# A change to a kernel

A Trainium2 kernel in raw Bass. Each change is traced through the code before it is run; then its result is given, and at the end why.

## The inputs

From the reference program:

~~~python
D_MODEL = 1024
BATCH = 1
SEQ = 256
DEPTH = 1
SSD_INNER = 2 * D_MODEL
SSD_HEAD_DIM = 64
SSD_HEADS = SSD_INNER // SSD_HEAD_DIM
SSD_GROUPS = 8
SSD_HEADS_PER_GROUP = SSD_HEADS // SSD_GROUPS
SSD_STATE = 128
SSD_CONV = 4
SSD_CHUNK = 128
SSD_CONV_DIM = SSD_INNER + 2 * SSD_GROUPS * SSD_STATE
SC_WIDTH = D_MODEL
SC_KERNEL = 3
N_EXPERTS = 64
TOP_K = 8
N_EXPERT_GROUPS = 8
TOPK_EXPERT_GROUPS = 4
D_EXPERT = 256
ROUTED_SCALE = 2.5
MOE_BLOCK = 128
LN_EPS = 1e-5
RMS_EPS = 1e-5
ALPHA = (2.0 * DEPTH) ** 0.25
BETA = (8.0 * DEPTH) ** -0.25
_IN_SIZES = (SSD_INNER, SSD_CONV_DIM, SSD_HEADS, SC_WIDTH, SC_WIDTH, SC_WIDTH, D_MODEL, D_MODEL)
IN_COLS = int(sum(_IN_SIZES))
IN_SPLITS = [int(v) for v in np.cumsum(_IN_SIZES)[:-1]]
DEPTH_2 = 2
HEAD_DIM = 64
FOX_HEADS = 8
FOX_WIDTH = FOX_HEADS * HEAD_DIM
POOL_GROUPS = 4
POOL_WINDOWS = (2, 4, 8, 16)
POOL_WIDTH = D_MODEL - FOX_WIDTH
POOL_GROUP_DIM = POOL_WIDTH // POOL_GROUPS
Q_BLOCK = 128
DECAY_LORA = 64
def setup_inputs(seed=0):
    out = dict(first_inputs(seed))
    for name, value in second_inputs(seed + 1).items():
        if name != "x":
            out[name + "_2"] = value
    return out
def setup_inputs(seed=0):
    import zlib
    import numpy as np
    out = dict(_drawn_inputs(seed))
    spreads = {}
    factors = {'ssd_conv_b': 8.0,
     'ssd_D': 7.569,
     'ssd_norm_w': 2.861,
     'hy_q_gain_2': 4.024,
     'hy_k_gain_2': 4.089,
     'rw_k_k_2': 6.462,
     'rw_ln_b_2': 6.932}
    for name, (base, spread) in spreads.items():
        noise = np.random.default_rng([zlib.crc32(name.encode()), seed]).standard_normal(out[name].shape)
        drawn = base * np.exp(spread * noise) if base else spread * noise
        out[name] = __import__('jax').numpy.asarray(drawn.astype(out[name].dtype))
    for name, factor in factors.items():
        out[name] = (out[name] * factor).astype(out[name].dtype)
    return out
~~~

## The kernel

This version passes the check below. Parts that the changes do not touch are left out, as marked.

~~~python
from contextlib import ExitStack
import concourse.bass as bass
from concourse import mybir
F32 = mybir.dt.float32
F32R = mybir.dt.float32r
I32 = mybir.dt.int32
ALU = mybir.AluOpType
ACT = mybir.ActivationFunctionType
AX_X = mybir.AxisListType.X
P = 128
T = 256
NT = T // P
D = 1024
# ... lines 14 to 21 left out
EXPERTS = 64
# ... lines 23 to 30 left out
CH = 64
# ... lines 32 to 36 left out
SLOTS = 6
TW = 2048
BANKS = 8
R_BUFS = (3, 14)
TILE_STAGES = [("ada1", 8), ("z", 8), ("xbc", 16), ("sc", 12), ("gates", 8), ("sc_out", 4), ("gate1a", 2), ("gate1b", 2),
               ("ssd_out", 8),
               ("w_o", 4), ("ada2", 8), ("gate2a", 2), ("moe", 3), ("gate2b", 2), ("hy_in", 10), ("hy_out", 4),
               ("ffn0", 3 * (D_FF // F_E)), ("rw_r", 4), ("rw_k", 4), ("rw_v", 4), ("rw_o", 4),
               ("ffn1", 3 * (D_FF // F_E))]
UNIT_STAGES = [("ada1", 8), ("h1T", 4), ("z", 8), ("dt", 3), ("xbc", 32), ("sc", 24), ("dec", 2), ("gates", 16), ("xsT", 8),
               ("BT", 2), ("ssd", 64), ("gate1a", 2), ("sc_out", 8), ("gate1b", 2), ("yT", 8), ("ssd_out", 8), ("w_o", 4),
               ("ada2", 8), ("gate2a", 2), ("h2T", 4), ("router", 3), ("gate2b", 2), ("moe", 0), ("a0T", 4), ("f", 3), ("hy_in", 10), ("qkT", 4),
# ... lines 49 to 63 left out
TILES = starts(TILE_STAGES)
UNITS = starts(UNIT_STAGES)
N_TILES = TILES["end"]
EXPERTS_BEFORE = {"moe": 0, "ffn0": 1, "ffn1": 1 + D_FF // F_E}
EXPERTS_OF = {"moe": 1, "ffn0": D_FF // F_E, "ffn1": D_FF // F_E}
SPLIT = ("z", "xbc", "sc", "gates", "ssd_out", "sc_out", "w_o", "moe", "hy_in", "hy_out", "ffn0", "rw_r", "rw_k", "rw_v", "rw_o", "ffn1")
ADA_ROWS = {"ada1": 0, "gate1a": 8, "gate1b": 10, "ada2": 12, "gate2a": 20, "gate2b": 22}
NEXT = {"ffn0": "rw_r"}
FIRST_STEP = starts([("solo", 8), ("mixed", 16), ("narrow", 12)])
FIRST_UNIT = starts([("solo", 8), ("pair", 16), ("quad", 40), ("over", 40)])
STEPS, W_UNITS, OVER = FIRST_STEP["end"], FIRST_UNIT["end"], FIRST_UNIT["end"] - EXPERTS
# ... lines 75 to 81 stand in the diff
def sets_of(i):
    n = ORDER[:i].count(ORDER[i])
    pair, quad, over = (FIRST_UNIT[name] for name in ("pair", "quad", "over"))
    mixed, narrow = FIRST_STEP["narrow"] - FIRST_STEP["mixed"], STEPS - FIRST_STEP["narrow"]
    return {"solo": [n], "mixed": [pair + n, quad + n, over + n],
            "narrow": [quad + mixed + 2 * n, quad + mixed + 2 * n + 1, over + mixed + narrow + n, over + mixed + n]}[ORDER[i]]
def groups_of(i):
    cuts = {"solo": [(0, 0, P)], "mixed": [(0, 0, 32), (0, 32, 64), (1, 64, 96), (2, 96, P)],
            "narrow": [(h, GROUP * h, GROUP * h + GROUP) for h in range(4)]}[ORDER[i]]
    return [(first_of(i) + h, slice(at, end)) for h, at, end in cuts]
FIRSTS = [sum(len(sets_of(n)) for n in range(i)) for i in range(STEPS)]
def first_of(i):
    return FIRSTS[i]
# ... lines 95 to 104 stand in the diff
    order = [("x", 0, 0), ("x", 0, 1)]
    for i in range(STEPS):
        order.append(("gu", i, 0))
# ... lines 108 to 116 left out
def mu(kind, i, n=0):
    return MOE[kind, i, n]
# ... lines 119 to 175 left out
ROUTE = starts([("iota", P), ("row", 16), ("part", 1), ("base", EXPERTS)])
ROWS = P * STEPS
OVER_COL = STEPS - FIRST_STEP["mixed"]
# ... lines 179 to 186 left out
def build(nc, a, out, dbg=None):
    with ExitStack() as ctx:
        ring_at = (nc.sbuf_base + 31) // 32 * 32
        ring = ctx.enter_context(nc.sbuf_tensor("ring", [P, SLOTS, TW], F32))
        ring_lo = nc.alloc_sbuf_tensor_at("ring_lo", [P, SLOTS, TW], F32R, offset=ring_at)
        arena_at = (nc.sbuf_base + 31) // 32 * 32
        arena = ctx.enter_context(nc.sbuf_tensor("arena", [P, 16 * TW], F32))
        arena_r = nc.alloc_sbuf_tensor_at("arena_r", [P, (R_BUFS[1] - R_BUFS[0]) * TW], F32R,
                                          offset=arena_at + R_BUFS[0] * TW * 4)
        last_r = nc.alloc_sbuf_tensor_at("last_r", [P, 2, TW], F32R, offset=arena_at + 14 * TW * 4)
# ... lines 197 to 206 left out
        def sem(name):
            if name not in sems:
                sems[name] = ctx.enter_context(nc.semaphore(name))
            return sems[name]
# ... lines 211 to 249 left out
        def full(eng, stage, i):
            eng.wait_ge(sem(f"ps_full{bank(stage, i)}"), use(stage, i) + 1)
# ... lines 252 to 266 left out
        def loaded(pe, stage, i, rounds=0):
            pe.wait_ge(sem(f"w_loaded{slot(stage, i)}"), ((TILES[stage] + i) // SLOTS + 1 + rounds) * 16)
        def used(mm, stage, i):
            mm.then_inc(sem(f"w_used{slot(stage, i)}"), 1)
        def splits(stage, i, rounds=0):
            s, n = slot(stage, i), i // SLOTS + 1
            for name, width in TILE_STAGES:
                if name == stage:
                    break
                if name in SPLIT:
                    n += sum((TILES[name] + m) % SLOTS == s for m in range(width))
# ... lines 278 to 289 left out
        for s in range(SLOTS):
            sem(f"w_loaded{s}")
            sem(f"w_used{s}")
# ... lines 293 to 311 left out
        b14, b15 = buf(14), buf(15)
        ssdp = b15[:, 0:456]
        rows1 = b15[:, 456:616]
        router_w = b15[:, 616:1128].rearrange("p (k e) -> p k e", e=EXPERTS)
# ... lines 316 to 325 left out
        cb_masked = b15[:, 1128:1384].rearrange("p (s n) -> p s n", s=2)
        y_part = b15[:, 1384:1896].rearrange("p (s n) -> p s n", s=2)
# ... lines 328 to 343 left out
        def routing(name, n):
            return b15[:, 1128 + route_small[name]:1128 + route_small[name] + n]
        key, expert_rows = pairs_of(routing("key", 16)), routing("rows", 192)
        key_gate, pair_no, slot_no = routing("key_gate", 16), routing("pair_no", 16), routing("slot_no", 16)
        key_int, pair_int = routing("key_int", 16).bitcast(I32), routing("pair_int", 16).bitcast(I32)
# ... lines 349 to 360 left out
        route = buf(1)[:, D + 256:D + 256 + ROUTE["end"]]
        table = buf(1)[:, D + 512:2 * D]
# ... lines 363 to 374 stand in the diff
        y_high, y_low = (w.rearrange("p (s n) -> p s n", s=2) for w in (rbuf(3), last_r[:, 1, :]))
        places_of = last_r[:, 0, 1536:2048].rearrange("p (s n) -> p s n", s=2)
        tok_at = table[:, 3 * STEPS + W_UNITS:5 * STEPS + W_UNITS].rearrange("p (t n) -> p t n", t=NT)
# ... lines 378 to 393 left out
        def hi_of(stage, i):
            return w_hi[slot(stage, i)] if stage in ("ffn0", "ffn1") else high3[(TILES[stage] + i) % 3]
# ... lines 396 to 406 left out
        pool_w = b15[:, 256:768].rearrange("p (g n) -> p g n", g=4)
        rows2 = b15[:, 64:200]
# ... lines 409 to 414 left out
        g2a, g2b = b14[:, D:2 * D], b15[0:32, D:2 * D]
# ... lines 416 to 423 left out
        mq = [b.rearrange("p (h s n) -> p h s n", h=8, s=4) for b in (b15, twin[:, 0:TW], spare[:, 1, :], buf(13))]
# ... lines 425 to 440 left out
        def _(sp):
            def tile(n):
                if n >= SLOTS:
                    sp.wait_ge(sem(f"w_used{n % SLOTS}"), n // SLOTS)
                sp.dma_start(ring[:, n % SLOTS, :], a["weights"][n]).then_inc(sem(f"w_loaded{n % SLOTS}"), 16)
            after_moe = TILES["hy_in"]
            for n in range(after_moe):
                tile(n)
            def after_rows(n):
                w = [w for w, s in ring_sets.items() if n % SLOTS in (s, s + 1, s + 2)][0]
                if n % SLOTS == ring_sets[w] + 2:
                    full(sp, "moe", mu("y", last_step(w), 1))
# ... lines 453 to 458 stand in the diff
                tile(n)
            sp.wait_ge(sem("acc_read"), 8)
            sp.dma_start(out[0].rearrange("(t p) n -> p t n", p=P), x).then_inc(sem("out_stored"), 16)
            sp.wait_ge(sem("out_stored"), 16)
            if dbg:
                for i, (name, ap) in enumerate(dbg):
                    src = {"arena": arena[:], "small": small[:]}[name]
                    sp.dma_start(ap, src).then_inc(sem("dbg"), 16)
                    sp.wait_ge(sem("dbg"), 16 * (i + 1))
        @block.gpsimd
        def _(pool):
            def row(dst, src):
                return pool.dma_start(dst, src.to_broadcast([P, src.shape[1]]))
            pool.dma_start(sml("c", 24), a["c"]).then_inc(sem("c_in"), 16)
            pool_step = Steps(pool, "pool_order")
            pool.dma_start(x, a["x"][0].rearrange("(t p) n -> p t n", p=P)).then_inc(sem("x_in"), 16)
# ... lines 475 to 477 left out
            pool.dma_start(b15[:, 616:1128], a["router_w"]).then_inc(sem("params1_in"), 16)
            row(rows1, a["rows1"]).then_inc(sem("params1_in"), 16)
# ... lines 480 to 487 left out
            rest_of_tiles("z", TILES["sc_out"] + 2 - TILES["z"], TILES["xbc"] - TILES["z"])
# ... lines 489 to 526 left out
            row(buf(7), a["ln1"]).then_inc(sem("ln_in"), 16)
            def gather(i):
                if i >= 3:
                    full(pool, "moe", mu("x", i - 3, 1))
                pool.indirect_dma_start(x_rows[i % 3], None, h2_rows,
                                        bass.IndirectOffsetOnAxis(ap=x_at[:, row_of(i):row_of(i) + 1], axis=0),
# ... lines 533 to 582 stand in the diff
            pool.wait_ge(sem("combined"), STEPS)
            pool.dma_start(b15[:, 768:1024], a["f_w"]).then_inc(sem("hy_params_in"), 16)
            row(b15[:, 64:200], a["rows2"]).then_inc(sem("hy_params_in"), 16)
            pool.dma_start(b15[:, 256:768], a["pool_w"]).then_inc(sem("hy_params_in"), 16)
            pool.dma_start(b14, a["bands"]).then_inc(sem("hy_params_in"), 16)
            all_read(pool, "hy_out", 4)
            pool.dma_start(buf(0, 2)[:, 0:KC * 288], a["lora1"]).then_inc(sem("lora_in"), 16)
# ... lines 590 to 596 stand in the diff
            row(buf(6)[:, 0:D], a["rw_kk_ka"][:, D:2 * D]).then_inc(sem("ka_rk_in"), 16)
            row(buf(7)[:, 0:D], a["rw_rk"]).then_inc(sem("ka_rk_in"), 16)
# ... lines 599 to 605 left out
            row(buf(12), a["rw_ln"]).then_inc(sem("rw_ln_in"), 16)
# ... lines 607 to 619 left out
        def _(pe):
# ... lines 621 to 625 left out
            def used_late(stage, i):
                late.append(f"w_used{slot(stage, i)}")
# ... lines 628 to 635 left out
            def product_tok(stage, lhs, unit, tile, ready=None, quarter_ready=None, by_quarter=None):
                for t in range(NT):
                    claim(pe, stage, unit + t)
                for half in range(2):
# ... lines 640 to 643 left out
                    for t in range(NT):
                        for k in range(4 * half, 4 * half + 4):
# ... lines 646 to 649 left out
                            head, mm = three(pb(stage, unit + t), [part[:, k, tokens(t)] for part in lhs], stage,
# ... lines 651 to 728 left out
            def experts(stage):
                before, count = EXPERTS_BEFORE[stage], EXPERTS_OF[stage]
                def gate_up(e, j, rounds, t, warm, turned=None):
                    if warm:
                        pe.wait_ge(sem(f"hid{t}"), before + e)
                    for k in range(KC):
                        if turned and k % 2 == 0:
                            was_read(pe, turned, k // 2)
                        tile = gate_up_tile(j, k // 4)
                        if t == 0 and k % 4 == 0:
                            split(stage, tile, rounds)
                        head, mm = three(ps[:, 5 - t, :], (hT_hi[:, k, tokens(t)], hT_lo[:, k, tokens(t)]),
                                         stage, tile, slice((k % 4) * 512, (k % 4 + 1) * 512), k == 0, k == KC - 1)
                        if k == 0:
                            carry(head)
                        if t == NT - 1 and k == 3:
                            used(mm, stage, tile)
                    mm.then_inc(sem(f"gu_full{t}"), 1)
                    if t == NT - 1:
                        used_late(stage, tile)
# ... lines 749 to 757 left out
                def down(e, tile, rounds, t, first, last):
                    pe.wait_ge(sem(f"hidT{t}"), before + e + 1)
                    if t == 0:
                        split(stage, tile, rounds)
                    for f in range(2):
                        for half in range(2):
                            fs = slice(f * P, (f + 1) * P)
                            head, mm = three(ps[:, 2 * t + half, :], (hidT_hi[:, t, fs], hidT_lo[:, t, fs]), stage, tile,
                                             slice(f * D + half * 512, f * D + half * 512 + 512),
                                             first and f == 0, last and f == 1)
                            if f == 0 and half == 0:
                                carry(head)
                    mm.then_inc(sem(f"down_done{t}"), 1)
                    if t == NT - 1:
                        used_late(stage, tile)
                def step(e, j, rounds=0, first=False, second=False):
                    warm = not first or before > 0
                    gate_up(e, j, rounds, 0, warm, turned=first and TURNED[stage])
                    if not first:
                        turn_hidden(e - 1, 1, warm)
                        down(e - 1, down_tile(j - 1), rounds, 0, second, False)
                    gate_up(e, j, rounds, 1, warm)
                    turn_hidden(e, 0, warm)
                    if not first:
                        down(e - 1, down_tile(j - 1), rounds, 1, second, False)
# ... lines 783 to 790 left out
                if stage == "moe":
# ... lines 792 to 804 left out
                    down(0, 2, 0, 0, True, True)
                    row_table()
                    banks_read((4, 5))
                    down(0, 2, 0, 1, True, True)
# ... lines 809 to 817 left out
                down(count - 1, down_tile(count - 1, True), 0, 0, False, True)
                down(count - 1, down_tile(count - 1, True), 0, 1, False, True)
# ... lines 820 to 867 left out
            def row_table():
                for half in range(2):
                    pe.wait_ge(sem("marks"), 5 + half)
                    mm = slot_table(row_sums, row_mark, range(8 * half, 8 * half + 8))
# ... lines 872 to 878 stand in the diff
                        claim(pe, "moe", mu("x", i, b))
                        for k in range(4):
                            mm = pe.transpose(pb("moe", mu("x", i, b))[:, k * P:(k + 1) * P],
                                              x_rows[i % 3][:, (4 * b + k) * P:(4 * b + k + 1) * P], ident)
                            if k == 0:
                                carry(mm)
# ... lines 885 to 909 stand in the diff
                            for h, (s, at) in enumerate(groups_of(i)):
                                mm = pe.matmul(pb("moe", mu("y", i, n))[at, :], hid_cols[:, i % 2, f, at],
                                               dn_w[s % SETS][:, f * D + n * 512:f * D + n * 512 + 512],
                                               start=(f == 0), stop=(f == 1), skip_group_check=True)
                                if n == f == h == 0:
                                    carry(mm)
                        filled(mm, "moe", mu("y", i, n))
                def combine(i):
# ... lines 918 to 920 left out
                    for t in range(NT):
                        for n in range(2):
                            for part in (y_high, y_low):
                                mm = pe.matmul(ps[:, 2 * t + n, :], places_of[:, i % 2, tokens(t)],
                                               part[:, i % 2, n * 512:(n + 1) * 512], start=False,
# ... lines 926 to 930 left out
                pe.wait_ge(sem("tables"), 3)
                for i in range(STEPS):
                    gate_up(i)
                    if i:
                        down(i - 1)
# ... lines 936 to 940 left out
                down(STEPS - 1)
                combine(STEPS - 2)
                combine(STEPS - 1)
            def partial(stage, u):
                claim(pe, stage, 2 * u)
                dst = pb(stage, 2 * u)
                for k in range(KC):
# ... lines 948 to 955 left out
                    if k == 3:
                        used(mm, stage, 2 * u)
                        for half in range(0 if stage == "ada1" else 2):
                            pe.wait_ge(sem("b_ada_in"), 16)
                            r = ADA_ROWS[stage] + 2 * u + half
                            pe.matmul(dst[32 * half:32 * half + 32, 256 * half:256 * half + 256],
                                      ident[0:24, r:r + 1].to_broadcast([24, 32]), ada_bias, start=False, stop=False,
# ... lines 963 to 1101 left out
            stack("f", b15[:, 768:1024].rearrange("p (k m) -> p k m", m=HEADS), HEADS, (hT_hi, hT_lo), rounded="a0_lo")
            for u in range(5):
                product_tok("hy_in", (hT_hi, hT_lo), 2 * u, 2 * u)
# ... lines 1105 to 1177 left out
                            quarter_ready=lambda q: pe.wait_ge(sem("variant_lo"), q + 1))
            for n, stage in ((1, "rw_k"), (2, "rw_v")):
# ... lines 1180 to 1186 stand in the diff
            small_product("la", 0, pb("la", 0)[64:128, 0:T], [(lora1[:, k, 64:128], variant[0][:, k, :]) for k in range(KC)])
# ... lines 1188 to 1194 stand in the diff
            for i in range(4):
                cols, t = slice(i // 2 * 512, i // 2 * 512 + 512), i % 2
                small_product("w2", i, pb("w2", i), [(lora_wa[0:64, tokens(t)], lora2[0:64, cols])])
# ... lines 1198 to 1204 stand in the diff
                                                     (lora_g2[:, tokens(t)], g2b[:, cols])])
            pe.wait_ge(sem("logw"), 1)
# ... lines 1207 to 1397 left out
        def _(act):
# ... lines 1399 to 1413 left out
            def round_tile(stage, i, rounds=0, turn=False):
                loaded(act, stage, i, rounds)
                s = slot(stage, i)
                if turn or (stage not in ("ffn0", "ffn1", "moe") and i >= 3):
                    act.wait_ge(sem(f"w_used{slot(stage, i - 3)}"), (TILES[stage] + i - 3) // SLOTS + 1)
# ... lines 1419 to 1505 left out
            def routed():
# ... lines 1507 to 1520 left out
                for i in range(STEPS):
# ... lines 1522 to 1524 left out
                    fn(sg_s[:, i % 2, :], pb("moe", mu("gu", i))[:, 0:F_E], ACT.Silu).then_inc(sem("sg_s"), 1)
# ... lines 1526 to 1534 left out
                round_tile("hy_in", 0)
                y_rounded(STEPS - 1)
                round_tile("hy_in", 1)
# ... lines 1538 to 1678 left out
            round_tiles("moe", 0, 1)
# ... lines 1680 to 1684 left out
            round_tile("moe", 2)
# ... lines 1686 to 1698 left out
            round_tile("hy_in", 2)
            stacked_sums("f")
            for t in range(NT):
                round_tile("hy_in", 3 + t)
                root_of_squares(t)
            hy = [q_tok, k_tok, v_tok, og, u_tok]
            for i in range(10):
# ... lines 1706 to 1710 left out
                    round_tile("hy_in", 7)
                    root(32)
                    round_tile("hy_in", 8)
                elif i % 2 == 0 and i:
                    round_ahead("hy_in", i // 2, 10)
                if i == 8:
                    act.wait_ge(sem(f"w_used{slot('hy_in', 7)}"), (TILES["hy_in"] + 7) // SLOTS + 1)
                    round_tile("hy_out", 0)
                    act.wait_ge(sem(f"w_used{slot('hy_in', 8)}"), (TILES["hy_in"] + 8) // SLOTS + 1)
# ... lines 1720 to 1879 left out
        def _(dve):
            step = Steps(dve, "dve_order")
            ts, tt, stt = dve.tensor_scalar, dve.tensor_tensor, dve.scalar_tensor_tensor
            M, A, S = ALU.mult, ALU.add, ALU.subtract
# ... lines 1884 to 1939 left out
            def modulation(stage):
                for u in range(4):
                    part = h_tok[:, :, u // 2 * 512:(u // 2 + 1) * 512]
                    full(dve, stage, 2 * u + 1)
                    mod = rows(pb(stage, 2 * u + 1), NT)
                    if u % 2 == 0:
                        step.read(stt(out=part, in0=mod, scalar=1.0, in1=part, op0=A, op1=M), stage, 2 * u + 1)
                    else:
                        step.read(tt(part, mod, part, A), stage, 2 * u + 1)
# ... lines 1949 to 1952 left out
            def rest_of_tile(stage, i, rounds=0):
                s = slot(stage, i)
                dve.wait_ge(sem(f"w_hi{s}"), splits(stage, i, rounds))
                tt(ring_lo[:, s, :], ring[:, s, :], hi_of(stage, i).bitcast(F32), S).then_inc(sem(f"w_split{s}"), 1)
# ... lines 1957 to 1964 left out
            def hT_parts(stage, gain=None, lo=13):
                for i in range(4):
# ... lines 1967 to 1969 left out
                    for c in range(chunks):
                        if gain is None:
                            at = slice(i * 512, (i + 1) * 512)
                            step.read(tt(rbuf(lo)[:, at], pb(stage, i), rbuf(4)[:, at].bitcast(F32), S), stage, i)
                        else:
                            j = 2 * i + c
                            ins = stt(out=hT_lo[:, j, :], in0=pb(stage, i)[:, c * T:(c + 1) * T],
                                      scalar=gain[:, j:j + 1], in1=hT_hi[:, j, :].bitcast(F32), op0=M, op1=S)
# ... lines 1978 to 1987 left out
            def placed(weigh):
# ... lines 1989 to 1992 left out
                part = route[:, ROUTE["part"]:ROUTE["part"] + 1]
# ... lines 1994 to 2001 left out
                step(tt(number, number, part[0:EXPERTS, :], A))
# ... lines 2003 to 2006 left out
                step(tt(excess, cnt, cap, S))
                step(ts(excess, excess, 1.0 / GROUP, None, M))
                step(ts(steps_over, numbers[:, 0:8], excess, None, ALU.is_lt))
# ... lines 2010 to 2016 stand in the diff
                weigh()
                dve.wait_ge(sem("slots"), 3)
                step(ts(owned, numbers[:, 0:OVER], upto_col, None, ALU.is_ge))
                step(tt(moved, upto_col, extra, S))
                step(ts(moved, moved, float(GROUP), float(ROWS), M, A))
                step(tt(moved, moved, cap, S))
                step(tt(moved, moved, base, S))
# ... lines 2024 to 2026 left out
                step(dve.tensor_copy(expert_rows, expert_sums))
                step(stt(out=w_at[:, EXPERTS:W_UNITS], in0=owner_sums, scalar=float(P),
                         in1=part.to_broadcast([P, OVER]), op0=M, op1=A), "tables")
                base_row, cap_row, moved_row = (rows(expert_rows[:, EXPERTS * v:EXPERTS * (v + 1)], NT) for v in range(3))
# ... lines 2031 to 2037 left out
            def experts(stage):
# ... lines 2039 to 2043 left out
                def hidden(e, t):
                    dve.wait_ge(sem(f"hidT_hi{t}"), before + e + 1)
                    tt(hidT_lo[:, t, :], ps[:, 6 + t, 0:T], hidT_hi[:, t, :].bitcast(F32), S).then_inc(sem(f"hidT{t}"), 1)
# ... lines 2047 to 2077 left out
            dve.wait_ge(sem("x_in"), 16)
# ... lines 2079 to 2095 left out
            def h1_rest(half):
                for c in range(4 * half, 4 * half + 4):
                    hT_hi_seen[0] += 1
                    dve.wait_ge(sem("hT_hi"), hT_hi_seen[0])
                    tt(h1_lo[:, c, :], h1_whole[:, c, :], hT_hi[:, c, :].bitcast(F32), S).then_inc(sem("h1_lo"), 1)
            def z0_rest(k):
# ... lines 2102 to 2106 left out
                tt(ring_lo[:, s, cols], ring[:, s, cols], hi_of("z", 0)[:, cols].bitcast(F32),
                   S).then_inc(sem("z0_split" if k < 3 else f"w_split{s}"), 1)
# ... lines 2109 to 2244 left out
            rest_of_tiles("moe", 0, 1)
# ... lines 2246 to 2277 left out
            rest_of_tile("moe", 2)
# ... lines 2279 to 2325 left out
                read(dve.tensor_copy(x_cols[:, 4:8, :], pb("moe", mu("x", i, 1)).rearrange(
                    "p (k n) -> p k n", n=P)), "moe", mu("x", i, 1))
# ... lines 2328 to 2359 left out
            rest_of_tile("hy_in", 0)
            for stage in ("gate2a", "gate2b"):
                was_read(dve, stage, 1)
            for t in range(NT):
                part = merged_rows[:, t, :]
# ... lines 2365 to 2375 left out
            rest_of_tile("hy_in", 1)
# ... lines 2377 to 2386 left out
            def a0_rest(i):
                for c in range(2 * i, 2 * i + 2):
                    hT_hi_seen[0] += 1
                    dve.wait_ge(sem("hT_hi"), hT_hi_seen[0])
                    tt(hT_lo[:, c, :], a0_whole[:, c, :], hT_hi[:, c, :].bitcast(F32), S).then_inc(sem("a0_lo"), 1)
# ... lines 2392 to 2396 left out
            rest_of_tile("hy_in", 2)
# ... lines 2398 to 2402 left out
                rest_of_tile("hy_in", 3 + t)
# ... lines 2404 to 2423 left out
            rest_of_tile("hy_in", 7)
# ... lines 2425 to 2429 left out
            rest_of_tile("hy_in", 8)
# ... lines 2431 to 2435 left out
            rest_of_tile("hy_in", 9)
# ... lines 2437 to 2463 left out
            step(tt(rbuf(13)[:, 0:D], buf(13)[:, 0:D], rbuf(4)[:, 0:D].bitcast(F32), S), "lo_catT")
            for i in range(2):
                at = slice(D + i * 512, D + (i + 1) * 512)
                dve.wait_ge(sem("hi_catT"), i + 2)
                step.read(tt(rbuf(13)[:, at], pb("attT", i), rbuf(4)[:, at].bitcast(F32), S), "attT", i)
# ... lines 2469 to 2496 left out
            def shift(q):
                c = slice(2 * q, 2 * q + 2)
                was_read(dve, "r0T", q)
                step(tt(shifted[:, c, 1:T], hT[:, c, 0:T - 1], hT[:, c, 1:T], S))
                step(ts(shifted[:, c, 0:1], hT[:, c, 0:1], -1.0, None, M))
            def rest_of_quarter(q):
                dve.wait_ge(sem("variant_hi"), q + 1)
                at = slice(q * 512, (q + 1) * 512)
                step(tt(rbuf(6)[:, at], buf(6)[:, at], rbuf(11)[:, at].bitcast(F32), S), "variant_lo")
# ... lines 2506 to 2510 left out
            def rest_of_variant(n, half):
                dve.wait_ge(sem("variant_hi"), 2 * n + half + 3)
                at = slice(half * D, (half + 1) * D)
                step(tt(rbuf(6 + n % 2)[:, at], buf(6 + n % 2)[:, at], rbuf(11 + n % 2)[:, at].bitcast(F32), S),
# ... lines 2515 to 2524 left out
            for n, m in enumerate((2, 3, 1, 4, 5), 1):
# ... lines 2526 to 2533 left out
                if 1 <= n < 4:
                    rest_ahead("rw_r", 2 * n - 2, 12)
# ... lines 2536 to 2542 stand in the diff
                    step(dve.tensor_reduce(sml("sq", 32), heads(buf(12)), AX_X, A))
                    step(ts(sml("sq", 32), sml("sq", 32), 1e-24, None, ALU.max), "root_asked")
# ... lines 2545 to 2565 left out
            for i in range(4):
                cols, t = slice(i // 2 * 512, i // 2 * 512 + 512), i % 2
                full(dve, "L", i)
                step(tt(a_til[:, t, cols], pb("L", i), logw[:, t, cols], S), "l_before")
# ... lines 2570 to 2580 left out
            step(tt(heads(buf(10)), heads(buf(10)), spread(v_mean, HD), S), "v_centred")
# ... lines 2582 to 2585 left out
            def tile_squares(t):
                step(tt(tile_heads(b15, t), tile_heads(b14, t), tile_heads(b14, t), M))
            def tile_spread(t):
                step(dve.tensor_reduce(sml("sq", 16, 16 * t), tile_heads(b15, t), AX_X, A))
# ... lines 2590 to 2596 left out
            def masked_products(q):
                for i in range(4):
                    full(dve, "rk", rk("ab", q, i))
                    pair = mq[q].rearrange("p (i j) (k s) n -> p i j k (s n)", j=2, k=2)[:, 2 * (i // 2):2 * (i // 2) + 2, i % 2, :, :]
                    read(tt(pair, pb("rk", rk("ab", q, i)).rearrange("p (i k n) -> p i k n", i=2, k=2),
                            rw_mask.unsqueeze(1).unsqueeze(1).to_broadcast([P, 2, 2, 2 * CH]), M), "rk", rk("ab", q, i))
# ... lines 2603 to 2606 left out
            def level(q, lv):
# ... lines 2608 to 2610 left out
                elif lv < 4:
                    if lv == 1:
                        dve.wait_ge(sem("rk_zero"), q + 1)
                    for b in range(2):
                        part = mq[q][:, 4 * b:4 * b + 4, :, :]
                        full(dve, "rk", rk(f"x{lv}", q, b))
                        read(tt(part[:, :, 1:3, :], pb("rk", rk(f"x{lv}", q, b)).rearrange("p (h s n) -> p h s n", h=4, s=2),
                                part.rearrange("p h (u v) n -> p h u v n", u=2)[:, :, :, 0, :], A),
# ... lines 2619 to 2697 left out
def _consts(np):
# ... lines 2699 to 2709 left out
    row, col = j % CH, np.arange(CH)[None, :]
    put("cum", ((j <= s) & same).astype(f))
    put("low", (col < row).astype(f))
    put("rw", np.concatenate([row < col, row <= col], 1).astype(f))
    put("eye", (row == col).astype(f))
# ... lines 2715 to 2724 left out
def _weights(np, v):
    out = np.empty((N_TILES, P, TW), np.float32)
# ... lines 2727 to 2730 left out
    def tok_tiles(w):
        for u in range(w.shape[1] // 512):
            for h in range(2):
                put(w[h * 512:(h + 1) * 512, u * 512:(u + 1) * 512].reshape(4, P, 512).transpose(1, 0, 2).reshape(P, TW))
    def feat_tiles(w):
        for u in range(w.shape[1] // 256):
            put(w[:, u * 256:(u + 1) * 256].reshape(8, P, 256).transpose(1, 0, 2).reshape(P, TW))
    def experts(each):
        waiting = None
        for g, u, d in each:
            tok_tiles(np.concatenate([g, u], 1))
            if waiting is not None:
                put(waiting)
            waiting = d.reshape(2, P, D).transpose(1, 0, 2).reshape(P, TW)
# ... lines 2745 to 2749 left out
    tok_tiles(np.concatenate(halves(0), 1))
# ... lines 2751 to 2758 left out
    for j in range(8):
        put(so[:, j * P:(j + 1) * P].reshape(16, P, P).transpose(1, 0, 2).reshape(P, TW))
    tok_tiles(v["w_o"][0])
    tok_tiles(np.concatenate(halves(3 * D), 1))
# ... lines 2763 to 2778 left out
def _route(np):
# ... lines 2780 to 2782 left out
    for t in range(NT):
        for j in range(8):
            c[:, ROUTE["row"] + 8 * t + j] = 8 * (t * P + p) + j + 1
    c[:, ROUTE["part"]] = p
    for i in range(STEPS):
        for unit, col in {"solo": ((0, 0),), "mixed": ((0, 0), (1, 2 * GROUP)), "narrow": ((0, 0), (1, GROUP))}[ORDER[i]]:
            c[:, ROUTE["base"] + sets_of(i)[unit]] = P * row_of(i) + col
    return c
def kernel(**v):
# ... lines 2792 to 2798 left out
    def ada_rows(b):
        m = b.reshape(2, 3, 2, 512)
        return np.concatenate([part.reshape(-1, 256) for i in range(2)
                               for part in (m[i, 1, 0], m[i, 0, 0], m[i, 1, 1], m[i, 0, 1], m[i, 2])], 0)
    def by_k(w):
        return w.reshape(KC, P, -1).transpose(1, 0, 2).reshape(P, -1)
# ... lines 2805 to 2816 stand in the diff
            v["ssd_conv_w"][0].reshape(4, 32, P).transpose(2, 1, 0).reshape(P, -1), cols(v["ssd_conv_b"]),
            v["sc_conv_w"][0].reshape(3, 8, P).transpose(2, 1, 0).reshape(P, -1), cols(v["ssd_norm_w"])], 1),
        "router_w": by_k(v["router_w"][0]),
        "rows1": np.concatenate([v["ssd_dt_bias"], v["ssd_A_log"], v["ssd_D"], v["router_bias"]], 1),
        "ln1": np.concatenate([v["ln1_g"], v["ln1_b"]], 1), "ln2": np.concatenate([v["ln2_g"], v["ln2_b"]], 1),
        "p2_params": np.concatenate([cols(v["mix_norm_2"]), cols(v["ffn_norm_2"]), cols(v["hy_pool_scale_2"]),
                                     cols(v["rw_mu_2"][0]), cols(v["ln2_g"]), cols(v["ln2_b"])], 1),
        "f_w": by_k(np.pad(hy[:, 4 * FOX_W:4 * FOX_W + FOX_H], ((0, 0), (0, HEADS - FOX_H)))),
        "rows2": np.concatenate([v["hy_f_bias_2"], v["hy_q_gain_2"], v["hy_k_gain_2"]], 1),
        "pool_w": v["hy_pool_w_2"][0].transpose(1, 0, 2).reshape(P, -1),
        "lora1": by_k(np.concatenate([v["rw_w1_2"][0], v["rw_a1_2"][0], v["rw_g1_2"][0]], 1)),
        "lora2": np.concatenate([v["rw_w2_2"][0], v["rw_a2_2"][0]], 0),
        "g2": v["rw_g2_2"][0],
        "rw_w0a0": np.concatenate([v["rw_w0_2"], v["rw_a0_2"]], 1),
        "rw_kk_ka": np.concatenate([v["rw_k_k_2"], v["rw_k_a_2"]], 1),
        "rw_rk": v["rw_r_k_2"].reshape(1, D),
        "rw_ln": np.concatenate([v["rw_ln_w_2"], v["rw_ln_b_2"]], 1),
# ... lines 2834 to 2844 left out
~~~

## The check

Each version is built for the chip and then run in the instruction-level simulator with its race detector on. The run must end, and the outputs must be finite and agree with the reference within bounds. A version can fail by a data race, a semaphore race, a deadlock, NaN or inf, wrong values, a read of memory that it has not written, or a refusal by the build. The simulator fills memory that was never written with NaN and refuses most reads of bytes that still belong to an earlier tile.

## Change 1, to the kernel above

~~~diff
--- before.py
+++ after.py
@@ -75,7 +75,7 @@
 GROUP = 32
 SETS = 6
 AHEAD = 3
-ORDER = [{"S": "solo", "X": "mixed", "Z": "narrow"}[c] for c in "SSZZSZXXXSZXXXXSZZSZZSZXXXXSZXZXXZXX"]
+ORDER = [{"S": "solo", "X": "mixed", "Z": "narrow"}[c] for c in "SSZSZSZXXXXZSZXZXZSZSZXXZXXZSZXXXXXX"]
 UNUSED = float(1 << 20)
 def row_of(i):
     return FIRST_STEP[ORDER[i]] + ORDER[:i].count(ORDER[i])
@@ -95,10 +95,12 @@
 STEP_OF = [i for i in range(STEPS) for _ in sets_of(i)]
 def weights_of(s):
     return sets_of(STEP_OF[s])[s - first_of(STEP_OF[s])]
+def by_sync(s):
+    return weights_of(s) < EXPERTS - 2
 def after_step(i):
     return [s for s in range(SETS, W_UNITS) if STEP_OF[s - SETS] == i]
-def requests(i):
-    return sum(len(sets_of(n)) for n in range(i % AHEAD, i + 1, AHEAD))
+def requests(i, sync):
+    return sum(by_sync(s) == sync for s in range(W_UNITS) if STEP_OF[s] in range(i % AHEAD, i + 1, AHEAD))
 def last_step(w):
     return max(STEP_OF[s] for s in range(w, W_UNITS, SETS))
 def moe_units():
@@ -363,12 +365,11 @@
         gate_tab = table[:, 0:STEPS]
         y_at, x_at = (table[:, STEPS * i:STEPS * (i + 1)].bitcast(I32) for i in (1, 2))
         w_at = table[:, 3 * STEPS:3 * STEPS + W_UNITS].bitcast(I32)
+        w_row = table[:, 5 * STEPS + W_UNITS:5 * STEPS + W_UNITS + EXPERTS].bitcast(I32)
         ring_sets = {2: 3, 5: 0}
         def ring_set(s):
             return ring[:, ring_sets[s]:ring_sets[s] + 2, :].rearrange("p s n -> p (s n)")
         gu_w = [buf(9, 2), buf(7, 2), ring_set(2), spare.rearrange("p s n -> p (s n)"), buf(5, 2), ring_set(5)]
-        def gu_half(s, half):
-            return gu_w[s % SETS][:, half * TW:(half + 1) * TW]
         dn_w = [buf(11), buf(12), ring[:, 5, :], twin[:, 0:TW], buf(13), ring[:, 2, :]]
         x_rows = [buf(4)[:, 0:D], buf(4)[:, D:2 * D], buf(0)[:, 0:D]]
         x_cols = buf(0)[:, D:2 * D].rearrange("p (k n) -> p k n", n=P)
@@ -453,6 +454,46 @@
                 else:
                     full(sp, "moe", mu("gu", last_step(w)))
                 tile(n)
+            def row_of_weights(s):
+                w = weights_of(s)
+                return bass.ds(sp.value_load(w_row[0:1, w:w + 1], min_val=0, max_val=(EXPERTS - 1) * P), P)
+            def gate_up(s):
+                sp.dma_start(gu_w[s % SETS], a["moe_gu"][row_of_weights(s), :]).then_inc(sem(f"gu_in{STEP_OF[s] % AHEAD}"), 16)
+            def down(s):
+                sp.dma_start(dn_w[s % SETS], a["moe_dn"][row_of_weights(s), :]).then_inc(sem(f"dn_in{STEP_OF[s] % AHEAD}"), 16)
+            def weights(s):
+                gate_up(s)
+                down(s)
+            sp.wait_ge(sem("tables"), 1)
+            sp.wait_ge(sem("x1_ready"), 1)
+            for s in (0, 1):
+                if by_sync(s):
+                    weights(s)
+            for s in (3, 4, 5):
+                sp.wait_ge(sem(f"w_used{s}"), (TILES["hy_in"] - 1 - s) // SLOTS + 1)
+            if by_sync(2):
+                weights(2)
+            sp.wait_ge(sem("down_done1"), 1)
+            for s in (1, 2):
+                sp.wait_ge(sem(f"w_used{s}"), (TILES["hy_in"] - 1 - s) // SLOTS + 1)
+            for s in (5, 3):
+                if by_sync(s):
+                    weights(s)
+            sp.wait_ge(sem("tables"), 4)
+            if by_sync(4):
+                weights(4)
+            for i in range(STEPS):
+                mine = [s for s in after_step(i) if by_sync(s)]
+                if mine:
+                    full(sp, "moe", mu("gu", i))
+                for s in mine:
+                    gate_up(s)
+                if i:
+                    mine = [s for s in after_step(i - 1) if by_sync(s)]
+                    if mine:
+                        full(sp, "moe", mu("y", i - 1, 1))
+                    for s in mine:
+                        down(s)
             for n in range(after_moe, after_moe + SLOTS):
                 after_rows(n)
             for n in range(after_moe + SLOTS, N_TILES):
@@ -533,50 +574,46 @@
                                         bounds_check=T - 1, oob_is_err=False).then_inc(sem(f"x_in{i % 3}"), 16)
             def rows_at(s):
                 return bass.IndirectOffsetOnAxis(ap=w_at[:, weights_of(s):weights_of(s) + 1], axis=0)
-            def gate_up(s, half):
-                pool.indirect_dma_start(gu_half(s, half), None, a[f"moe_gu{half}"], rows_at(s), bounds_check=EXPERTS * P - 1,
-                                        oob_is_err=False).then_inc(sem(f"gu{half}_in{STEP_OF[s] % AHEAD}"), 16)
-            def weights(s):
-                for half in range(2):
-                    gate_up(s, half)
-                down(s)
+            def gate_up(s):
+                pool.indirect_dma_start(gu_w[s % SETS], None, a["moe_gu"], rows_at(s), bounds_check=EXPERTS * P - 1,
+                                        oob_is_err=False).then_inc(sem(f"x_in{STEP_OF[s] % 3}"), 16)
             def down(s):
                 pool.indirect_dma_start(dn_w[s % SETS], None, a["moe_dn"], rows_at(s), bounds_check=EXPERTS * P - 1,
-                                        oob_is_err=False).then_inc(sem(f"dn_in{STEP_OF[s] % AHEAD}"), 16)
-            pool.wait_ge(sem("tables"), 1)
-            pool.wait_ge(sem("x1_ready"), 1)
-            weights(0)
-            weights(1)
-            for s in (3, 4, 5):
-                pool.wait_ge(sem(f"w_used{s}"), (TILES["hy_in"] - 1 - s) // SLOTS + 1)
-            weights(2)
+                                        oob_is_err=False).then_inc(sem(f"over_dn_in{STEP_OF[s] % AHEAD}"), 16)
+            def weights(s):
+                gate_up(s)
+                down(s)
             pool.wait_ge(sem("h2_stored"), 16)
             pool.wait_ge(sem("tables"), 3)
+            pool.wait_ge(sem("x1_ready"), 1)
             gather(0)
             gather(1)
+            for s in (0, 1, 2):
+                if not by_sync(s):
+                    weights(s)
             pool.wait_ge(sem("down_done1"), 1)
             for s in (1, 2):
                 pool.wait_ge(sem(f"w_used{s}"), (TILES["hy_in"] - 1 - s) // SLOTS + 1)
-            weights(5)
-            weights(3)
+            for s in (5, 3):
+                if not by_sync(s):
+                    weights(s)
             pool.wait_ge(sem("tables"), 4)
             gather(2)
-            weights(4)
+            if not by_sync(4):
+                weights(4)
             for i in range(STEPS):
                 if i + 3 < STEPS:
                     gather(i + 3)
-                if after_step(i):
-                    pool.wait_ge(sem("gu_first"), i + 1)
-                for s in after_step(i):
-                    gate_up(s, 0)
-                if after_step(i):
+                mine = [s for s in after_step(i) if not by_sync(s)]
+                if mine:
                     full(pool, "moe", mu("gu", i))
-                for s in after_step(i):
-                    gate_up(s, 1)
+                for s in mine:
+                    gate_up(s)
                 if i:
-                    if after_step(i - 1):
+                    mine = [s for s in after_step(i - 1) if not by_sync(s)]
+                    if mine:
                         full(pool, "moe", mu("y", i - 1, 1))
-                    for s in after_step(i - 1):
+                    for s in mine:
                         down(s)
             full(pool, "moe", mu("gu", STEPS - 1))
             row(buf(0), a["ln2"]).then_inc(sem("ln_in"), 16)
@@ -590,7 +627,7 @@
             pool.dma_start(buf(1)[:, 512:512 + D], a["lora2"]).then_inc(sem("lora_in"), 16)
             pool.dma_start(b14[:, D:2 * D], a["g2"][0:P, :]).then_inc(sem("lora_in"), 16)
             pool.dma_start(b15[0:32, D:2 * D], a["g2"][P:160, :]).then_inc(sem("lora_in"), 16)
-            row(b15[:, 0:D], a["rw_kk_ka"][:, 0:D]).then_inc(sem("kk_in"), 16)
+            row(b15[:, 0:D], a["rw_kk_ka"][:, 0:D]).then_inc(sem("lora_in"), 16)
             full(pool, "r0T", 3)
             row(buf(3), a["rw_w0a0"]).then_inc(sem("w0a0_in"), 16)
             full(pool, "lg", 1)
@@ -872,7 +909,7 @@
                 mm.then_inc(sem("slots"), 1)
             def routed():
                 def turn_rows(i):
-                    pe.wait_ge(sem(f"x_in{i % 3}"), 16 * (i // 3 + 1))
+                    pe.wait_ge(sem(f"x_in{i % 3}"), 16 * (i // 3 + 1 + requests(i, False)))
                     if i == 1:
                         pe.wait_ge(sem("tables"), 4)
                     for b in range(2):
@@ -885,25 +922,27 @@
                         filled(mm, "moe", mu("x", i, b))
                 def gate_up(i):
                     claim(pe, "moe", mu("gu", i))
+                    if requests(i, True):
+                        pe.wait_ge(sem(f"gu_in{i % AHEAD}"), 16 * requests(i, True))
                     for k in range(KC):
                         if k % 4 == 0:
-                            pe.wait_ge(sem(f"gu{k // 4}_in{i % AHEAD}"), 16 * requests(i))
                             was_read(pe, "moe", mu("x", i, k // 4))
                         for h, (s, at) in enumerate(groups_of(i)):
                             mm = pe.matmul(pb("moe", mu("gu", i))[at, :], x_cols[:, k, at],
-                                           gu_half(s, k // 4)[:, k % 4 * 512:k % 4 * 512 + 512], start=(k == 0),
+                                           gu_w[s % SETS][:, k * 512:(k + 1) * 512], start=(k == 0),
                                            stop=(k == KC - 1), skip_group_check=True)
                             if k == h == 0:
                                 carry(mm)
-                        if k == 3:
-                            mm.then_inc(sem("gu_first"), 1)
                     filled(mm, "moe", mu("gu", i))
                 def turn_hid(i):
                     was_read(pe, "moe", mu("gu", i))
                     turn("moe", mu("hid", i), [hid_s[:, i % 2, f * P:(f + 1) * P] for f in range(2)])
                 def down(i):
                     was_read(pe, "moe", mu("hid", i))
-                    pe.wait_ge(sem(f"dn_in{i % AHEAD}"), 16 * requests(i))
+                    if requests(i, True):
+                        pe.wait_ge(sem(f"dn_in{i % AHEAD}"), 16 * requests(i, True))
+                    if requests(i, False):
+                        pe.wait_ge(sem(f"over_dn_in{i % AHEAD}"), 16 * requests(i, False))
                     for n in range(2):
                         claim(pe, "moe", mu("y", i, n))
                         for f in range(2):
@@ -1180,7 +1219,7 @@
                 for u in range(2):
                     product_tok(stage, (variant_hi[n % 2], variant_lo[n % 2]), 2 * u, 2 * u,
                                 ready=lambda half: pe.wait_ge(sem("variant_lo"), 2 * n + half + 3))
-            pe.wait_ge(sem("lora_in"), 64)
+            pe.wait_ge(sem("lora_in"), 80)
             pe.wait_ge(sem("variant"), 10)
             small_product("lw", 0, pb("lw", 0)[0:64, 0:T], [(lora1[:, k, 0:64], variant[1][:, k, :]) for k in range(KC)])
             pe.wait_ge(sem("variant"), 12)
@@ -1188,7 +1227,7 @@
             pe.wait_ge(sem("variant"), 14)
             small_product("lg", 0, pb("lg", 0)[:, 0:T], [(lora1[:, k, 128:256], variant[1][:, k, :]) for k in range(KC)])
             small_product("lg", 1, pb("lg", 1)[0:32, 0:T], [(lora1[:, k, 256:288], variant[1][:, k, :]) for k in range(KC)])
-            pe.wait_ge(sem("lora_in"), 64)
+            pe.wait_ge(sem("lora_in"), 80)
             was_read(pe, "lw", 0)
             was_read(pe, "la", 0)
             all_read(pe, "lg", 2)
@@ -1198,7 +1237,7 @@
             for i in range(4):
                 cols, t = slice(i // 2 * 512, i // 2 * 512 + 512), i % 2
                 small_product("a2", i, pb("a2", i), [(lora_wa[64:128, tokens(t)], lora2[64:128, cols])])
-            pe.wait_ge(sem("lora_in"), 64)
+            pe.wait_ge(sem("lora_in"), 80)
             for i in range(4):
                 cols, t = slice(i // 2 * 512, i // 2 * 512 + 512), i % 2
                 small_product("g2", i, pb("g2", i), [(lora_g[:, tokens(t)], g2a[:, cols]),
@@ -2010,7 +2049,8 @@
                 step(dve.tensor_reduce(extra, steps_over, AX_X, A), "marks")
                 dve.wait_ge(sem("slots"), 2)
                 step(stt(out=w_at[:, 0:EXPERTS], in0=rank_sums, scalar=float(P),
-                         in1=part.to_broadcast([P, EXPERTS]), op0=M, op1=A), "tables")
+                         in1=part.to_broadcast([P, EXPERTS]), op0=M, op1=A))
+                step(ts(w_row[0:1, :], w_at[0:1, 0:EXPERTS], (EXPERTS - 1) * P, None, ALU.min), "tables")
                 step(stt(out=larger, in0=numbers[:, 0:EXPERTS], scalar=order,
                          in1=route[0:EXPERTS, ROUTE["base"]:ROUTE["base"] + EXPERTS], op0=ALU.is_equal, op1=M))
                 step(dve.tensor_reduce(base, larger, AX_X, A))
@@ -2536,7 +2576,7 @@
                     if n < 3:
                         rest_ahead("rw_r", 2 * n - 1, 12)
                 if n == 3:
-                    dve.wait_ge(sem("kk_in"), 16)
+                    dve.wait_ge(sem("lora_in"), 80)
                     all_read(dve, "rw_k", 4)
                     step(tt(kk, k_hat, rows(b15[:, 0:D], NT), M))
                     step(tt(buf(12), buf(13), buf(13), M))
@@ -2805,12 +2845,11 @@
     def expert_rows(w):
         return w.reshape(EXPERTS, -1, P, w.shape[2]).transpose(0, 2, 1, 3).reshape(EXPERTS * P, -1)
     o_dt = INNER + XBC
-    gate_up = expert_rows(np.concatenate([v["w_gate"][0], v["w_up"][0]], 2))
     hy = v["hy_w_in_2"][0]
     arrays = {
         "x": v["x"], "c": np.concatenate([cols(v["c"])] + [cols(v["b_ada"].reshape(2, 3, D)[0, n]) for n in (1, 0)], 1), "consts": _consts(np), "bands": _bands(np), "weights": _weights(np, v),
         "b_ada": ada_rows(v["b_ada"]), "route": _route(np),
-        "moe_gu0": gate_up[:, :TW], "moe_gu1": gate_up[:, TW:],
+        "moe_gu": expert_rows(np.concatenate([v["w_gate"][0], v["w_up"][0]], 2)),
         "moe_dn": expert_rows(v["w_down"][0]),
         "ssd_params": np.concatenate([
             by_k(v["w_in"][0][:, o_dt:o_dt + HEADS]),
~~~

### Trace

1. The diff, in order.
- `ORDER` gets a new string of 36 letters.
- `by_sync(s)` is new; `requests(i, sync)` splits the count by issuing queue.
- `w_row` is a new view of `table`; `gu_half` goes.
- SP gets row loads into registers, `gate_up`, `down` and a step loop, on `gu_in*` and `dn_in*`.
- Pool keeps units 62 and up, on `x_in*` and `over_dn_in*`; the `gu_first` wait goes.
- `kk_in` becomes `lora_in`, and four waits become 80.
- PE `turn_rows`, `gate_up` and `down` wait on the new counts.
- DVE adds a `ts(... ALU.min)` that writes `w_row`.
- On the host, `moe_gu0` and `moe_gu1` become `moe_gu`.

2. `ORDER`. "SSZSZSZXXXXZSZXZXZSZSZXXZXXZSZXXXXXX" has S at 0, 1, 3, 5, 12, 18, 20, 28: 8. Z is at 2, 4, 6, 11, 13, 15, 17, 19, 21, 24, 27, 29: 12. The other 16 are X. These match `FIRST_STEP`. Units total 8 + 16*3 + 12*4 = 104 = `W_UNITS`. Each column appears once.

3. Who issues what. `by_sync` is weight unit < 62. Solos are 0..7, pairs 8..23, quads 24..63, overs 64..103. The last narrow (n = 11) takes 40 + 22 = 62 and 63, so step 29 is wholly on Pool. Steps 0, 1, 2 hold sets 0, 1 and 2..5. Set 2 is unit 40, set 3 is 41, sets 4 and 5 are overs. SP therefore preloads 0, 1, 2, 3; Pool preloads 5 and 4. Every set below 6 is issued exactly once, and `after_step` covers 6..103 once, because each is filtered by the same predicate.

4. Can a request of step i+3 satisfy the wait of step i on a shared `gu_in{i % 3}`? Set s is issued after gu of `STEP_OF[s - 6]`. For that step to be earlier than i, steps i, i+1, i+2 must fit in the five sets s-5..s-1. The smallest three-step sums in the new order are SSZ = 6 and SZS = 6; XXX is 9. None is 5 or less. So s of step i+3 waits at least for gu(i), which PE fills after its `gu_in` wait for step i. Closed. The same holds for `dn_in` and `over_dn_in`, whose requests follow `full(..., mu("y", i - 1, 1))`, after PE's wait in `down`.

5. Is `x_in{i % 3}` safe with two kinds of increments? `turn_rows(i)` waits `16 * (i // 3 + 1 + requests(i, False))`. For i = 0: 16, only `gather(0)`. For i = 2: 16 * (0 + 1 + 2) = 48, from `gather(2)`, set 5, set 4. For i = 4 (Z, sets 7..10, overs 9 and 10): residue 1 has steps 1 and 4, so 16 * (1 + 1 + 2) = 64 from gathers 1 and 4 and two overs. Increments that could come early are `gather(i + 3)`, held by `full(pool, "moe", mu("x", i, 1))`, and Pool's gate/up requests of step i+3, held by gu(≥ i) as in step 4. Both follow the wait. All increments of one wait must arrive, so a partial DMA count cannot pass it; the Trainium skill's DMA page says only the full 16 per DMA means landed, and warns about two DMAs sharing a semaphore. Here the wait is for the whole sum.

6. Can the earlier wait deadlock? `turn_rows(i+1)` now needs Pool's gate/up requests of step i+1, which need gu(j), j ≤ i. The call lies in omitted lines, but `order = [("x", 0, 0), ("x", 0, 1)]` followed by `("gu", i, 0)` puts x(0) alone ahead of gu(0), and `x_cols` has one copy, so x(i+1) belongs after gu(i). Pool reaches trip i after at most y(i-2, 1); `down(i - 1)` stands before the omitted lines of trip i. For i = 28: step 29's four sets need gu of the steps holding sets six earlier, none later than 28. Last trips have empty `after_step`, so no wait on gu is issued. No cycle appears.

7. SP's own cycle. SP at trip i waits gu(i), issues, then waits y(i-1, 1). PE `gate_up(i+1)` needs SP trips ≤ i, which need y(i-2, 1) and gu(i) first. PE `down(i)` runs after `gate_up(i+1)`, and its sets need y(i-1) or earlier, met by `down(i-1)`. The `hy_in` tile loads now come after this loop; ACT and DVE round `hy_in` tile 0 after their routed loops, so nothing in those loops waits on them.

8. Does PE wait for every weight it reads? Sync gate/up: `gu_in`. Pool gate/up: `x_in` in `turn_rows(i)`, earlier on PE. Down: both semaphores. Step 29 has sync requests of earlier steps only, which is an already met wait. Buffer reuse across the two queues, as set s by SP over s-6 by Pool, passes through PE's `ps_full`. Removing `gu_first` is consistent: the whole 4096-column buffer is overwritten only after the full gu.

9. The preload guards. SP waits `tables` 1, `x1_ready`, `w_used3..5` before set 2, then `down_done1`, `w_used1`, `w_used2` before set 3. Set 3 formerly also followed `h2_stored` and `tables` 3 on Pool. Does that matter for `spare` and `twin`? `down_done1` comes after `row_table` and after the last expert products. What else lives in those two buffers before is in omitted lines; the printed lines show no other reader, so this stays a residual risk. Set 4 keeps `tables` 4; sets 4 and 5 follow `tables` 3 for their over columns.

10. `w_row`. Columns 5*36 + 104 = 284 to 348 of a 512-column `table`; `tok_at` ends at 284. `route` ends at D + 256 + 209 = D + 465, below D + 512. DVE writes partition 0 from `w_at` through a chained `step`, then signals `tables`; SP waits `tables` 1 before the first `value_load`. Values are expert * 128 capped at 8064, exact in fp32, so 8064 + 128 = 8192 rows stays inside. The signal count is unchanged, since the name moved from one step to the next. The later load of `lora1` into buffer 1 follows `hy_out`, whose tiles SP loads after its last row read.

11. SP makes about two `value_load` calls per set, near 120 in all. Whether each holds a register is not visible; the Trainium skill does not say. This is a build risk only.

12. Shapes. `moe_gu` is [8192, 4096]; `gu_w` is [128, 4096]; `k * 512` equals the old half indexing. `moe_dn` is [8192, 2048] into 2048 columns. Plain loads on SP need no cast.

13. `lora_in`: lora1, lora2, two g2 pieces and kk give 5 * 16 = 80. The kk row follows directly on Pool with no wait between, so 80 is reached; the three PE waits and the DVE one are 80. The kk destination is written at the same place in Pool's order as before.

14. Weighing. No printed line gives a fault. The riskiest new access is Pool's over gate/up DMA sharing `x_in*`; the six-set minimum over three steps and `full(pool, "moe", mu("x", i - 3, 1))` close it. What remains is register supply on SP and the unseen users of `spare` and `twin`. The forecast is that it passes.

Verdict before the run: it passes the check (chance of passing: 76 in 100).

### Result

The version passed the check.

## Why change 1 passed

A near version failed with a semaphore race:

~~~text
SemaphoreRace: PE (I-6588) waits for semaphore $126 gu_in0 >= 16, which can be met by SP (I-240) (incremented it to 16) and also by SP (I-330) (incremented it to 32): on hardware the wait may pass after either.
~~~

From that version to this one:

~~~diff
--- before.py
+++ after.py
@@ -76,5 +76,5 @@
 SETS = 6
 AHEAD = 3
-ORDER = [{"S": "solo", "X": "mixed", "Z": "narrow"}[c] for c in "SSXXSZSZXZSZXZSZXXZXZXZXZSZSZXXXXXXX"]
+ORDER = [{"S": "solo", "X": "mixed", "Z": "narrow"}[c] for c in "SSZSZSZXXXXZSZXZXZSZSZXXZXXZSZXXXXXX"]
 UNUSED = float(1 << 20)
 def row_of(i):
~~~

The easiest break is a preload that belongs to step 3. SP issues sets 0, 1, 2, 5, 3 and 4 without waiting for `mu("gu", 0)` where `by_sync` holds, and steps 0 and 3 share `gu_in0`. PE's first wait there is `16 * requests(0, True)` = 16.

The line that keeps it right is the new `ORDER`. "SSZ" gives step 0 set 0, step 1 set 1 and step 2 sets 2 to 5, so all six preloads belong to steps 0 to 2. Step 3's first set is 6, which SP issues after `full(sp, "moe", mu("gu", i))` with i = 0, and PE fills that bank only after its wait. Later, no three consecutive steps hold fewer than six sets.

The near version differs only in `ORDER`. "SSXX" gives steps 0 to 2 the sets 0 to 4; set 5 is step 3's pair unit 9, which is below 62 and so is issued by SP in the preload. Its increment takes `gu_in0` from 16 to 32 with nothing ordering it after PE's wait or after set 0's increment, which that wait counts. The message fits: 16 by one SP instruction, 32 by another. It gives ids only, so sets 0 and 5 are the likely pair.

The rule against two unordered increments meeting one wait is the message's; the DMA page also warns of two in-flight DMAs sharing a semaphore.

On a chip. No chip run of this version is shown, and a pass in the simulator leaves that open.

The trace in hindsight. Step 4 decided it: three consecutive steps never hold fewer than 6 sets, recounted over the new `ORDER`. Its premise "Set s is issued after gu of `STEP_OF[s - 6]`" covers sets from 6 on; the preloads need step 3, which places sets 0 to 5 in steps 0, 1 and 2. The two were not joined explicitly, but the count covers the preloads too: six sets in steps 0 to 2 are sets 0 to 5. The near version fails that count, since its "SSX" holds only 5.

Step 9 left earlier users of `spare` and `twin` to left-out lines, step 6 inferred the place of the `turn_rows` calls, and step 11 left register supply open. The result settles these for the build and the simulator only.

To carry over. When steps that share a semaphore modulo `AHEAD` draw on a ring of `SETS` buffers, check that every `AHEAD` consecutive steps hold at least `SETS` sets, the first ones included, since otherwise the unguarded preload of `SETS` sets reaches a set of step `AHEAD`.
